# A change to a kernel

A Trainium2 kernel in Tile. Each change is traced through the code before it is run; then its result is given, and at the end why.

## The inputs

From the reference program:

~~~python
D_MODEL = 1024
BATCH = 1
SEQ = 2048
DEPTH = 1
DEC_BATCH = 1
DEC_SEQ = 64
PAST_LEN = 512
CHUNK = 64
D_PLE = 256
D_A = 1024
CONV_W = 3
H_B = 8
K_B = 128
V_B = 128
D_B = H_B * V_B
SPLIT_SIZES = (D_A, D_A, D_A, D_A, H_B * K_B, H_B * K_B, D_B, D_B, D_MODEL, D_MODEL)
N_IN = 4 * D_A + 2 * H_B * K_B + 2 * D_B + 2 * D_MODEL
EPS = 1e-6
QK_SCALE = K_B ** -0.5
kernel_name = 'hybrid_shortconv_hgrn2_stream_step'
_drawn_inputs = setup_inputs
def setup_inputs(seed: int = 0) -> dict:
    key = jax.random.key(seed)
    ks = jax.random.split(key, 20)
    nrm = jax.random.normal
    f32 = jnp.float32
    return {
        'x_prompt': nrm(ks[0], (BATCH, SEQ, D_MODEL), f32),
        'x_sample': nrm(ks[1], (DEC_BATCH, DEC_SEQ, D_MODEL), f32),
        'state_conv': nrm(ks[2], (DEPTH, DEC_BATCH, CONV_W - 1, D_A), f32),
        'state_hgrn': 0.5 * nrm(ks[3], (DEPTH, DEC_BATCH, H_B, K_B, V_B), f32),
        'p_prompt': nrm(ks[4], (DEPTH, BATCH, SEQ, D_PLE), f32),
        'p_sample': nrm(ks[5], (DEPTH, DEC_BATCH, DEC_SEQ, D_PLE), f32),
        'w_in': nrm(ks[6], (DEPTH, D_MODEL, N_IN), f32) * D_MODEL ** -0.5,
        'conv_w': nrm(ks[7], (DEPTH, CONV_W, D_A), f32) * CONV_W ** -0.5,
        'lb_raw': 0.1 * nrm(ks[8], (DEPTH + 1, H_B * K_B), f32),
        'g_pre': 1.0 + 0.05 * nrm(ks[9], (DEPTH, D_MODEL), f32),
        'g_onorm': 1.0 + 0.05 * nrm(ks[10], (DEPTH, D_B), f32),
        'w_a_out': nrm(ks[11], (DEPTH, D_A, D_MODEL), f32) * D_A ** -0.5,
        'w_b_out': nrm(ks[12], (DEPTH, D_B, D_MODEL), f32) * D_B ** -0.5,
        'w_o': nrm(ks[13], (DEPTH, D_MODEL, D_MODEL), f32) * D_MODEL ** -0.5,
        'g_post': 1.0 + 0.05 * nrm(ks[14], (DEPTH, D_MODEL), f32),
        'g_ple': 1.0 + 0.05 * nrm(ks[15], (DEPTH, D_MODEL), f32),
        'w_ple_gate': nrm(ks[16], (DEPTH, D_MODEL, D_MODEL), f32) * D_MODEL ** -0.5,
        'w_ple_proj': nrm(ks[17], (DEPTH, D_PLE, D_MODEL), f32) * D_PLE ** -0.5,
    }
def setup_inputs(seed=0):
    import zlib
    import numpy as np
    out = dict(_drawn_inputs(seed))
    spreads = {}
    factors = {'g_ple': 8.0}
    for name, (base, spread) in spreads.items():
        noise = np.random.default_rng([zlib.crc32(name.encode()), seed]).standard_normal(out[name].shape)
        drawn = base * np.exp(spread * noise) if base else spread * noise
        out[name] = __import__('jax').numpy.asarray(drawn.astype(out[name].dtype))
    for name, factor in factors.items():
        out[name] = (out[name] * factor).astype(out[name].dtype)
    return out
~~~

## The kernel

This version passes the check below. Lines that stand in the diff are not repeated here, as marked.

~~~python
# ... lines 1 to 4 stand in the diff
from concourse.masks import make_identity
from concourse._compat import with_exitstack
F32 = mybir.dt.float32
F32R = mybir.dt.float32r
I32 = mybir.dt.int32
AF = mybir.ActivationFunctionType
ALU = mybir.AluOpType
PSUM = bass.MemoryType.PSUM
P = 128
D = 1024
KB = D // P
NH = 8
CH = 64
SEQ = 2048
DEC = 64
TOK = SEQ + DEC
PLE = 256
EPS = 1e-6
QK_SCALE = 128 ** -0.5
VA, BA, CA, ZA, QQ, FF, IV, ZB, GA, GB = range(10)
W_A, W_B, W_O, W_G = 80, 88, 96, 104
# ... lines 26 to 53 stand in the diff
def hybrid_step(
    ctx: ExitStack,
    tc: tile.TileContext,
    x_tok: bass.AP,
    x_fm: bass.AP,
    p_fm: bass.AP,
    w_blk: bass.AP,
    w_ple: bass.AP,
    vecs: bass.AP,
    hist0: bass.AP,
    s0: bass.AP,
    y_fm: bass.AP,
    conv_p: bass.AP,
    conv_s: bass.AP,
    hgrn_p: bass.AP,
    hgrn_s: bass.AP,
):
# ... lines 71 to 83 stand in the diff
    uid = [0]
    def nm(s):
# ... lines 86 to 92 stand in the diff
    ident = const.tile([P, P], F32, tag="ident", name="ident")
    make_identity(nc, ident)
    ones = const.tile([P, 1], F32, tag="ones", name="ones")
    V.memset(ones, 1.0)
    mhalf = const.tile([P, 1], F32, tag="mhalf", name="mhalf")
    V.memset(mhalf, -0.5)
    caus = const.tile([P, P], I32, tag="caus", name="caus")
    tri = rt(P)
# ... lines 101 to 107 stand in the diff
    for i in range(2):
        t = const.tile([P, NT, P], F32, tag=f"att{i}", name=f"att{i}")
        V.memset(t, 0.0)
        atts.append(t)
    vec = const.tile([P, 9, KB], F32, tag="vec", name="vec")
    G.dma_start(vec, vecs)
    g_pre, g_on, g_post, g_ple = (vec[:, i, :] for i in range(4))
    cw = [vec[:, 4 + i, :] for i in range(3)]
    lb0, lb1 = vec[:, 7, :], vec[:, 8, :]
    lbt = const.tile([P, 4, KB], F32, tag="lbt", name="lbt")
    lb, omlb, nomlb = lbt[:, 0, :], lbt[:, 1, :], lbt[:, 2, :]
    tmp = lbt[:, 3, :]
    V.tensor_tensor(tmp, lb0, lb1, ALU.max)
    V.tensor_tensor(lb, lb0, tmp, ALU.subtract)
    V.tensor_tensor(omlb, lb1, tmp, ALU.subtract)
    A.activation(lb, lb, AF.Exp)
    A.activation(omlb, omlb, AF.Exp)
    V.tensor_tensor(tmp, lb, omlb, ALU.add)
    V.reciprocal(tmp, tmp)
    V.tensor_tensor(lb, lb, tmp, ALU.mult)
    V.tensor_scalar(omlb, lb, -1.0, 1.0, ALU.mult, ALU.add)
    V.tensor_scalar(nomlb, lb, 1.0, -1.0, ALU.mult, ALU.add)
    hist_p = const.tile([P, KB, 2], F32, tag="histp", name="hist_p")
# ... lines 131 to 137 stand in the diff
        else:
            V.tensor_copy(hi, src)
        (V if lo_eng == "dve" else G).tensor_tensor(lo, src, hi.bitcast(F32), ALU.subtract)
    def big_tile(slot):
        return big.tile([P, 2, KB, TB], F32R, tag=slot, name=nm(slot))
    def load_w(idx):
        parts = []
        for hf in range(2):
            raw = wp.tile([P, 4, P], F32, tag="raw", name=nm("raw"), bufs=3)
            SP.dma_start(raw, w_blk[idx, hf])
            hi = wp.tile([P, 4, P], F32R, tag="hi", name=nm("hi"))
            lo = wp.tile([P, 4, P], F32R, tag="lo", name=nm("lo"))
            with tc.high_priority():
# ... lines 151 to 157 stand in the diff
        hi, lo = w[k // 4]
        whi, wlo = hi[:, k % 4, :], lo[:, k % 4, :]
        T.matmul(ps, whi, act[:, 0, k, c], start=k == 0, stop=False)
        T.matmul(ps, whi, act[:, 1, k, c], start=False, stop=False)
        last[0] = T.matmul(ps, wlo, act[:, 0, k, c], start=False, stop=k == KB - 1).ins
    def gemm_ps(s):
        return psg.tile([P, 512], F32, tag="pg", name=nm("pg"))[:, : s["n"]]
    def cols_of(s):
        return slice(s["off"], s["off"] + s["n"])
    def gemm(idx, act, segs):
        w = load_w(idx)
        outs = []
        for s in segs:
            ps = gemm_ps(s)
# ... lines 172 to 177 stand in the diff
        pss = [gemm_ps(s) for _ in idxs]
        for ps, w in zip(pss, ws):
            for k in range(KB - 1):
                mm3(ps, w, act, k, cols_of(s))
        with placed():
            for ps, w in zip(pss, ws):
                mm3(ps, w, act, KB - 1, cols_of(s))
        return pss
    def tiles_of(n):
        return [(i, i * P, min(P, n - i * P)) for i in range((n + P - 1) // P)]
    def rstd_of(ms_ap, out_ap, scale):
        V.tensor_scalar(out_ap, ms_ap, scale, EPS, ALU.mult, ALU.add)
        shape = [out_ap.shape[0], out_ap.shape[1]]
        G.tensor_tensor(out_ap, out_ap, mhalf[: shape[0], :].to_broadcast(shape), ALU.pow)
    def spread(cols, n):
        pb = ps_attn()
        with placed():
            for i, o, ln in tiles_of(n):
                T.matmul(
                    pb[:, o : o + ln], cols[:ln, i : i + 1].to_broadcast([ln, P]), ident[:ln, :ln], start=True, stop=True
                )
        r = rt(n)
        A.copy(r, pb[:, :n])
        return r
    def col_rstd(acc, n):
        pc = ps_attn()
        cols = small.tile([P, NT], F32, tag="cols", name=nm("cols"))
        with placed():
            for i, o, ln in tiles_of(n):
                T.matmul(pc[:ln, i : i + 1], acc[:, o : o + ln], ones, start=True, stop=True)
        nf = n // P
        if nf:
            rstd_of(pc[:, :nf], cols[:, :nf], 1.0 / D)
        if n % P:
            rstd_of(pc[: n % P, nf : nf + 1], cols[: n % P, nf : nf + 1], 1.0 / D)
        return cols
    def prenorm(segs, h):
        for s in segs:
            n = s["n"]
            cols = small.tile([P, NT], F32, tag="cols", name=nm("cols"))
# ... lines 218 to 224 stand in the diff
                rstd_of(sc[:ln, 0:1], cols[:ln, i : i + 1], 1.0 / D)
            s["cols"] = cols
        yield
        for s in segs:
            n = s["n"]
            rs = spread(s["cols"], n)
            c = slice(s["off"], s["off"] + n)
            for k in range(KB):
                xk = rt(n)
                SP.dma_start(xk, x_fm[k * P : (k + 1) * P, s["t0"] : s["t0"] + n])
# ... lines 235 to 503 stand in the diff
            evac(1, pss[1:])
            j0 = 2
        else:
            j0 = 0
        for j in range(j0, KB):
# ... lines 509 to 526 stand in the diff
        rs = spread(cols, n)
        for j in range(KB):
            t = rt(n)
            V.scalar_tensor_tensor(t, xo[:, j, c], g_ple[:, j : j + 1], rs, ALU.mult, ALU.mult)
            split(t, h2[:, 0, j, c], h2[:, 1, j, c])
    def load_p(segs):
        ph = []
        for s in segs:
            n = s["n"]
            row = []
# ... lines 537 to 566 stand in the diff
            yield
    def run(gen, n=None):
        got = None
        for i, got in enumerate(gen):
            if n is not None and i + 1 == n:
                break
# ... lines 573 to 606 stand in the diff
                run(out, 1)
# ... lines 608 to 635 stand in the diff
    import numpy as np
    import concourse.bacc as bacc
    from concourse.bass_utils import run_bass_kernel_spmd
    i = {k: np.asarray(v) for k, v in inputs.items()}
# ... lines 640 to 647 stand in the diff
    vecs = np.stack(rows).reshape(9, KB, P).transpose(2, 0, 1)
    arrays = dict(
        x_tok=x,
        x_fm=x.T,
        p_fm=p.T,
        w_blk=w,
        w_ple=blocked(i["w_ple_proj"][0]),
        vecs=vecs,
        hist0=i["state_conv"][0, 0].reshape(2, KB, P).transpose(2, 1, 0),
        s0=i["state_hgrn"][0, 0],
    )
    arrays = {k: np.ascontiguousarray(v) for k, v in arrays.items()}
    outs = dict(y_fm=(D, TOK), conv_p=(P, KB, 2), conv_s=(P, KB, 2), hgrn_p=(NH, P, P), hgrn_s=(NH, P, P))
    nc = bacc.Bacc("TRN2", target_bir_lowering=False, num_devices=1)
    args = {k: nc.dram_tensor(k, a.shape, mybir.dt.from_np(a.dtype), kind="ExternalInput").ap() for k, a in arrays.items()}
    args |= {k: nc.dram_tensor(k, s, F32, kind="ExternalOutput").ap() for k, s in outs.items()}
    with tile.TileContext(nc) as tc:
        hybrid_step(tc, **args)
    r = run_bass_kernel_spmd(nc, [arrays], core_ids=[0]).results[0]
# ... lines 667 to 670 stand in the diff
~~~

## The check

Each version is built for the chip and then run in the instruction-level simulator with its race detector on. The run must end, and the outputs must be finite and agree with the reference within bounds. A version can fail by a data race, a semaphore race, a deadlock, NaN or inf, wrong values, a read of memory that it has not written, or a refusal by the build. The simulator fills memory that was never written with NaN and refuses most reads of bytes that still belong to an earlier tile. Tile gives a tile its slot at its first write; tiles of one tag take their slots in the order in which the code first writes them, while other ready work may be reordered; a deadlock over slots is found when the kernel is built.

## Change 1, to the kernel above

~~~diff
--- before.py
+++ after.py
@@ -1,4 +1,5 @@
 from contextlib import ExitStack, nullcontext
+from functools import partial
 import concourse.bass as bass
 import concourse.tile as tile
 from concourse import mybir
@@ -26,28 +27,28 @@
 LEAD = (1, 1, 5, 1)
 REST = 3
 PRE = 5
-TAIL = (1, 1, 3, 1)
-BLOCKS = [[512], [512], [512], [320, 256]]
+RING = 15
+TAIL = (1, 1, 4, 1)
+TAIL2 = (1, 1, 3, 1)
+CUT = 512
+BLOCKS = [[288, 288], [512], [512], [512]]
 def plan():
     out, t0 = [], 0
     for sizes in BLOCKS:
-        segs, off = [], 0
-        for n in sizes:
-            g, runs, o = [], [], 0
-            n_p = max(0, min(n, SEQ - t0))
-            while o < n_p:
-                ln = min(2 * CH, n_p - o)
-                g.append(dict(off=o, len=ln, sample=False, first=t0 + o == 0))
-                o += ln
-            if n_p:
-                runs.append((0, n_p, False))
-            if n > n_p:
-                g.append(dict(off=n_p, len=n - n_p, sample=True, first=False))
-                runs.append((n_p, n - n_p, True))
-            segs.append(dict(t0=t0, off=off, n=n, groups=g, runs=runs, last=t0 <= SEQ - 1 < t0 + n))
-            t0 += n
-            off += n
-        out.append(segs)
+        n = sum(sizes)
+        segs = [dict(t0=t0 + sum(sizes[:i]), off=sum(sizes[:i]), n=w) for i, w in enumerate(sizes)]
+        runs, groups = [], []
+        for lo, hi, sample in ((0, CUT, False), (CUT, CUT + DEC, True), (CUT + DEC, TOK, False)):
+            a, b = max(lo, t0) - t0, min(hi, t0 + n) - t0
+            if a < b:
+                runs.append((a, b - a, sample))
+                for o in range(a, b, 2 * CH):
+                    groups.append(dict(off=o, len=min(2 * CH, b - o), sample=sample, first=t0 + o == 0))
+        npair = sum(g["len"] == 2 * CH for g in groups)
+        assert all(g["len"] == 2 * CH for g in groups[:npair])
+        parts = [groups[i : i + 4] for i in range(0, npair, 4)] + [[g] for g in groups[npair:]]
+        out.append(dict(t0=t0, n=n, segs=segs, runs=runs, npair=npair, parts=parts, groups=groups, last=t0 + n == TOK))
+        t0 += n
     assert t0 == TOK
     return out
 @with_exitstack
@@ -71,13 +72,12 @@
     nc = tc.nc
     V, A, G, T, SP = nc.vector, nc.scalar, nc.gpsimd, nc.tensor, nc.sync
     blocks = plan()
-    TB = max(sum(s["n"] for s in b) for b in blocks)
-    NS = max(s["n"] for b in blocks for s in b)
-    NT = (NS + P - 1) // P
+    TB = max(b["n"] for b in blocks)
+    NT = 4
     const = ctx.enter_context(tc.tile_pool(name="const", bufs=1))
     big = ctx.enter_context(tc.tile_pool(name="big", bufs=1))
     wp = ctx.enter_context(tc.tile_pool(name="wp", bufs=4))
-    ring = ctx.enter_context(tc.tile_pool(name="ring", bufs=18))
+    ring = ctx.enter_context(tc.tile_pool(name="ring", bufs=RING))
     small = ctx.enter_context(tc.tile_pool(name="small", bufs=4))
     psg = ctx.enter_context(tc.tile_pool(name="psg", bufs=5, space=PSUM))
     psa = ctx.enter_context(tc.tile_pool(name="psa", bufs=3, space=PSUM))
@@ -86,7 +86,7 @@
         uid[0] += 1
         return f"{s}_{uid[0]}"
     def rt(n=None):
-        t = ring.tile([P, NS + 4], F32, tag="r", name=nm("r"))
+        t = ring.tile([P, TB + 4], F32, tag="r", name=nm("r"))
         return t if n is None else t[:, :n]
     def ps_attn():
         return psa.tile([P, 512], F32, tag="pa", name=nm("pa"))
@@ -101,7 +101,7 @@
     G.memset(tri, 1.0)
     G.affine_select(out=tri, in_=tri, pattern=[[1, P]], compare_op=ALU.is_ge, fill=0.0, base=0, channel_multiplier=-1)
     V.tensor_copy(caus, tri)
-    keep = const.tile([P, NS], F32, tag="keep", name="keep")
+    keep = const.tile([P, TB], F32, tag="keep", name="keep")
     V.memset(keep, 1.0)
     V.memset(keep.rearrange("p (c t) -> p c t", t=CH)[:, :, 0:1], 0.0)
     atts = []
@@ -131,7 +131,7 @@
     V.memset(hist_p, 0.0)
     hist_s = const.tile([P, KB, 2], F32, tag="hists", name="hist_s")
     G.dma_start(hist_s, hist0)
-    state = const.tile([P, NH, P], F32, tag="state", name="state")
+    states = [None] * NH
     def split(src, hi, lo, hi_eng="act", lo_eng="dve"):
         if hi_eng == "act":
             A.copy(hi, src)
@@ -151,7 +151,7 @@
                 split(raw, hi, lo)
             parts.append((hi, lo))
         return parts
-    last = [None]
+    last, hooks = [None], []
     def placed():
         return tc.issue_after(last[0]) if last[0] is not None else nullcontext()
     def mm3(ps, w, act, k, c):
@@ -172,6 +172,8 @@
             for k in range(KB):
                 mm3(ps, w, act, k, cols_of(s))
             outs.append(ps)
+            if hooks:
+                hooks.pop(0)()
         return outs
     def gemm_late(idxs, act, s):
         ws = [load_w(i) for i in idxs]
@@ -218,7 +220,7 @@
             for i, o, ln in tiles_of(n):
                 sc = small.tile([P, 2], F32, tag="ss2", name=nm("ss2"))
                 for hf in range(2):
-                    xt = wp.tile([P, 512], F32, tag="raw", name=nm("xt"), bufs=3)
+                    xt = rt(512)
                     SP.dma_start(xt[:ln], x_tok[s["t0"] + o : s["t0"] + o + ln, hf * 512 : hf * 512 + 512])
                     A.activation(xt[:ln], xt[:ln], AF.Square, accum_out=sc[:ln, hf : hf + 1])
                 V.tensor_tensor(sc[:ln, 0:1], sc[:ln, 0:1], sc[:ln, 1:2], ALU.add)
@@ -235,269 +237,225 @@
                 V.scalar_tensor_tensor(xk, xk, g_pre[:, k : k + 1], rs, ALU.mult, ALU.mult)
                 split(xk, h[:, 0, k, c], h[:, 1, k, c])
                 yield
-    def path_a(segs, h, a, js):
-        for j in js:
-            p_c = gemm(CA * 8 + j, h, segs)
-            cs = []
-            for s, ps in zip(segs, p_c):
-                t = rt(s["n"])
-                A.copy(t, ps)
-                cs.append(t)
+    def path_a(bl, h, a):
+        segs, n = bl["segs"], bl["n"]
+        for j in range(KB):
+            ct = rt(n)
+            for s, ps in zip(segs, gemm(CA * 8 + j, h, segs)):
+                A.copy(ct[:, cols_of(s)], ps)
             yield
-            p_v = gemm(VA * 8 + j, h, segs)
-            cv = []
-            for s, ps, ct in zip(segs, p_v, cs):
-                u = rt()
-                pos = 0
-                conv = rt(s["n"])
-                for o, ln, smp in s["runs"]:
-                    hist = hist_s if smp else hist_p
-                    G.tensor_copy(u[:, pos : pos + 2], hist[:, j, :])
-                    V.tensor_tensor(u[:, pos + 2 : pos + 2 + ln], ps[:, o : o + ln], ct[:, o : o + ln], ALU.mult)
-                    G.tensor_copy(hist[:, j, :], u[:, pos + ln : pos + ln + 2])
-                    d = conv[:, o : o + ln]
-                    V.tensor_scalar(d, u[:, pos : pos + ln], cw[0][:, j : j + 1], None, ALU.mult)
-                    for w in (1, 2):
-                        V.scalar_tensor_tensor(d, u[:, pos + w : pos + w + ln], cw[w][:, j : j + 1], d, ALU.mult, ALU.add)
-                    pos += ln + 2
-                cv.append(conv)
+            u, conv = rt(), rt(n)
+            pos = [r[0] + 2 * i for i, r in enumerate(bl["runs"])]
+            hists = [hist_s if r[2] else hist_p for r in bl["runs"]]
+            for q, hist in zip(pos, hists):
+                G.tensor_copy(u[:, q : q + 2], hist[:, j, :])
+            for s, ps in zip(segs, gemm(VA * 8 + j, h, segs)):
+                for (o, ln, _), q in zip(bl["runs"], pos):
+                    lo, hi = max(o, s["off"]), min(o + ln, s["off"] + s["n"])
+                    if lo < hi:
+                        V.tensor_tensor(
+                            u[:, q + 2 + lo - o : q + 2 + hi - o], ps[:, lo - s["off"] : hi - s["off"]], ct[:, lo:hi], ALU.mult
+                        )
+            for (o, ln, _), q, hist in zip(bl["runs"], pos, hists):
+                d = conv[:, o : o + ln]
+                A.mul(d, u[:, q : q + ln], cw[0][:, j : j + 1])
+                for w in (1, 2):
+                    V.scalar_tensor_tensor(d, u[:, q + w : q + w + ln], cw[w][:, j : j + 1], d, ALU.mult, ALU.add)
+                G.tensor_copy(hist[:, j, :], u[:, q + ln : q + ln + 2])
             yield
-            p_z = gemm(ZA * 8 + j, h, segs)
-            zs = []
-            for s, ps in zip(segs, p_z):
-                t = rt(s["n"])
-                A.activation(t, ps, AF.Sigmoid)
-                V.tensor_tensor(t, ps, t, ALU.mult)
-                zs.append(t)
+            z = rt(n)
+            for s, ps in zip(segs, gemm(ZA * 8 + j, h, segs)):
+                A.activation(z[:, cols_of(s)], ps, AF.Sigmoid)
+                V.tensor_tensor(z[:, cols_of(s)], ps, z[:, cols_of(s)], ALU.mult)
             yield
-            p_b = gemm(BA * 8 + j, h, segs)
-            for s, ps, z, conv in zip(segs, p_b, zs, cv):
-                c = slice(s["off"], s["off"] + s["n"])
-                V.tensor_tensor(z, ps, z, ALU.mult)
-                V.tensor_tensor(conv, z, conv, ALU.mult)
-                split(conv, a[:, 0, j, c], a[:, 1, j, c])
+            for s, ps in zip(segs, gemm(BA * 8 + j, h, segs)):
+                V.tensor_tensor(z[:, cols_of(s)], ps, z[:, cols_of(s)], ALU.mult)
+            V.tensor_tensor(conv, z, conv, ALU.mult)
+            split(conv, a[:, 0, j, :n], a[:, 1, j, :n])
             yield
-    def gates(segs, h, idx):
-        sg = []
-        for s, ps in zip(segs, gemm(idx, h, segs)):
-            t = rt(s["n"])
+    def gates(bl, h, idx):
+        t = rt(bl["n"])
+        for s, ps in zip(bl["segs"], gemm(idx, h, bl["segs"])):
+            A.activation(t[:, cols_of(s)], ps, AF.Sigmoid)
+        return t
+    def chunks(t):
+        return t.rearrange("p (c t) -> p c t", t=CH)
+    def head_prep(bl, h, hd):
+        segs, n, npair = bl["segs"], bl["n"], bl["npair"]
+        nch, np1, np3 = n // CH, npair * P, npair * 3 * CH
+        sf, lg, b, eq = rt(n), rt(n), rt(n), rt(n)
+        for s, ps in zip(segs, gemm(FF * 8 + hd, h, segs)):
+            A.activation(sf[:, cols_of(s)], ps, AF.Sigmoid)
+        A.activation(lg, sf, AF.Ln, bias=lb[:, hd : hd + 1], scale=omlb[:, hd : hd + 1])
+        V.tensor_scalar(sf, sf, nomlb[:, hd : hd + 1], omlb[:, hd : hd + 1], ALU.mult, ALU.add)
+        V.tensor_tensor_scan(b, keep[:, :n], lg, 0.0, ALU.mult, ALU.add)
+        ref = chunks(b)[:, :, CH // 2 - 1 : CH // 2]
+        V.tensor_tensor(chunks(lg), chunks(b), ref.to_broadcast([P, nch, CH]), ALU.subtract)
+        qc = small.tile([P, 2, TB // CH], F32, tag="qc", name=nm("qc"))
+        f, r = qc[:, 0, :nch], qc[:, 1, :nch]
+        A.activation(r, ref.rearrange("p c o -> p (c o)"), AF.Exp)
+        A.activation(eq, lg, AF.Exp)
+        A.activation(lg, lg, AF.Exp, scale=-1.0)
+        V.tensor_tensor(f[:, 1:nch], r[:, 1:nch], chunks(eq)[:, : nch - 1, CH - 1], ALU.mult)
+        V.tensor_copy(f[:, 0:1], r[:, 0:1])
+        for g in bl["groups"]:
+            if g["sample"]:
+                c = g["off"] // CH
+                V.tensor_copy(f[:, c : c + 1], r[:, c : c + 1])
+        ke = ring.tile([P, TB // P * 3 * CH + CH], F32, tag="ke", name=nm("ke"), bufs=2)
+        ke4 = ke[:, :np3].rearrange("p (g c t) -> p g c t", c=3, t=CH)
+        f1, f2 = f[:, 0 : 2 * npair : 2], f[:, 1 : 2 * npair : 2]
+        def pairs(t):
+            return t[:, :np1].rearrange("p (g c t) -> p g c t", c=2, t=CH)
+        V.tensor_tensor(ke4[:, :, 0:3:2, :], pairs(sf), pairs(lg), ALU.mult)
+        V.tensor_tensor(ke4[:, :, 1, :], ke4[:, :, 0, :], f2.unsqueeze(2).to_broadcast([P, npair, CH]), ALU.mult)
+        V.tensor_tensor(f2, f2, f1, ALU.mult)
+        if n > np1:
+            V.tensor_tensor(ke[:, np3 : np3 + n - np1], sf[:, np1:n], lg[:, np1:n], ALU.mult)
+        yield
+        qe, qx = rt(n), rt(n)
+        for s, ps in zip(segs, gemm(QQ * 8 + hd, h, segs)):
+            t = qe[:, cols_of(s)]
             A.activation(t, ps, AF.Sigmoid)
-            sg.append(t)
-        return sg
-    def head_prep(segs, h, hd):
-        p_f = gemm(FF * 8 + hd, h, segs)
-        st = []
-        for s, ps in zip(segs, p_f):
-            n, nch = s["n"], s["n"] // CH
-            d = dict()
-            sf = rt(n)
-            A.activation(sf, ps, AF.Sigmoid)
-            lg = rt(n)
-            A.activation(lg, sf, AF.Ln, bias=lb[:, hd : hd + 1], scale=omlb[:, hd : hd + 1])
-            V.tensor_scalar(sf, sf, nomlb[:, hd : hd + 1], omlb[:, hd : hd + 1], ALU.mult, ALU.add)
-            b = rt(n)
-            V.tensor_tensor_scan(b, keep[:, :n], lg, 0.0, ALU.mult, ALU.add)
-            b3 = b.rearrange("p (c t) -> p c t", t=CH)
-            ref = b3[:, :, CH // 2 - 1 : CH // 2]
-            lg3 = lg.rearrange("p (c t) -> p c t", t=CH)
-            V.tensor_tensor(lg3, b3, ref.to_broadcast([P, nch, CH]), ALU.subtract)
-            qc = small.tile([P, 2, NS // CH], F32, tag="qc", name=nm("qc"))
-            r = qc[:, 1, :nch]
-            A.activation(r, ref.rearrange("p c o -> p (c o)"), AF.Exp)
-            eq = rt(n)
-            A.activation(eq, lg, AF.Exp)
-            A.activation(lg, lg, AF.Exp, scale=-1.0)
-            eq3 = eq.rearrange("p (c t) -> p c t", t=CH)
-            f = qc[:, 0, :nch]
-            if nch > 1:
-                V.tensor_tensor(f[:, 1:nch], r[:, 1:nch], eq3[:, : nch - 1, CH - 1], ALU.mult)
-            V.tensor_copy(f[:, 0:1], r[:, 0:1])
-            for g in s["groups"]:
-                if g["sample"] and g["off"]:
-                    c = g["off"] // CH
-                    V.tensor_copy(f[:, c : c + 1], r[:, c : c + 1])
-            npair = sum(g["len"] == P for g in s["groups"])
-            np3 = npair * 3 * CH
-            ke = ring.tile([P, NS // P * 3 * CH], F32, tag="ke", name=nm("ke"), bufs=2)
-            pr = slice(0, npair * P)
-            pair4 = lambda t: t[:, pr].rearrange("p (g c t) -> p g c t", c=2, t=CH)
-            ke4 = ke[:, :np3].rearrange("p (g c t) -> p g c t", c=3, t=CH)
-            if npair:
-                V.tensor_tensor(ke4[:, :, 0:3:2, :], pair4(sf), pair4(lg), ALU.mult)
-                f2 = f[:, 1 : 2 * npair : 2].unsqueeze(2)
-                V.tensor_tensor(ke4[:, :, 1, :], ke4[:, :, 0, :], f2.to_broadcast([P, npair, CH]), ALU.mult)
-                V.tensor_tensor(f[:, 1 : 2 * npair : 2], f[:, 1 : 2 * npair : 2], f[:, 0 : 2 * npair : 2], ALU.mult)
-            if n > npair * P:
-                V.tensor_tensor(ke[:, np3 : np3 + n - npair * P], sf[:, npair * P : n], lg[:, npair * P : n], ALU.mult)
-            d.update(eq=eq, eq3=eq3, f=f, ke=ke, np3=np3, npair=npair)
-            st.append(d)
-        yield st
-        p_q = gemm(QQ * 8 + hd, h, segs)
-        for s, ps, d in zip(segs, p_q, st):
-            n, nch = s["n"], s["n"] // CH
-            sq = rt(n)
-            A.activation(sq, ps, AF.Sigmoid)
-            V.scalar_tensor_tensor(sq, ps, QK_SCALE, sq, ALU.mult, ALU.mult)
-            V.tensor_tensor(sq, sq, d["eq"], ALU.mult)
-            qx = rt(n)
-            V.tensor_tensor(
-                qx.rearrange("p (c t) -> p c t", t=CH),
-                sq.rearrange("p (c t) -> p c t", t=CH),
-                d["f"].unsqueeze(2).to_broadcast([P, nch, CH]),
-                ALU.mult,
-            )
-            d.update(qe=sq, qx=qx)
-        yield
-        p_v = gemm(IV * 8 + hd, h, segs)
-        for s, ps, d in zip(segs, p_v, st):
-            vt = rt(s["n"])
-            A.copy(vt, ps)
-            d["vt"] = vt
-        yield
-        p_z = gemm(ZB * 8 + hd, h, segs)
-        zs = []
-        for s, ps in zip(segs, p_z):
-            t = rt(s["n"])
+            V.scalar_tensor_tensor(t, ps, QK_SCALE, t, ALU.mult, ALU.mult)
+        V.tensor_tensor(qe, qe, eq, ALU.mult)
+        V.tensor_tensor(chunks(qx), chunks(qe), f.unsqueeze(2).to_broadcast([P, nch, CH]), ALU.mult)
+        yield
+        vt = rt(n)
+        for s, ps in zip(segs, gemm(IV * 8 + hd, h, segs)):
+            A.copy(vt[:, cols_of(s)], ps)
+        yield
+        z = rt(n)
+        for s, ps in zip(segs, gemm(ZB * 8 + hd, h, segs)):
+            t = z[:, cols_of(s)]
             A.activation(t, ps, AF.Sigmoid)
             V.tensor_tensor(t, ps, t, ALU.mult)
-            zs.append(t)
-        yield zs
+        yield dict(eq=eq, f=f, ke=ke, np1=np1, np3=np3, qe=qe, qx=qx, vt=vt, z=z, last=bl["last"])
     cnt = [0]
     def cols3(t, nt):
         return t[:, : nt * P].rearrange("p (g c) -> p g c", c=P)
-    def head_attn(segs, hd, st):
-        outs = []
-        for s, d in zip(segs, st):
-            gs = s["groups"]
-            nt = len(gs)
-            npair = d["npair"]
-            ke, np3, qe, qx = d["ke"], d["np3"], d["qe"], d["qx"]
-            def ke_cols(i, g, part):
-                if g["len"] == P:
-                    b0 = i * 3 * CH
-                    return ke[:, b0 : b0 + CH] if part == 0 else ke[:, b0 + CH : b0 + 3 * CH]
-                b0 = np3 + g["off"] - npair * P
+    def head_attn(gs, d, hd, ob):
+        nt, ln = len(gs), gs[0]["len"]
+        o0, n = gs[0]["off"], nt * ln
+        ke, qe, z = d["ke"], d["qe"], d["z"]
+        def tile3():
+            if nt == 1:
+                return small.tile([P, 1, P], F32, tag="one", name=nm("one"))
+            return cols3(rt(), nt)
+        def ke_cols(g, both):
+            if ln == CH:
+                b0 = d["np3"] + g["off"] - d["np1"]
                 return ke[:, b0 : b0 + CH]
-            spans = []
-            if npair:
-                spans.append((slice(0, npair), P))
-            for i in range(npair, nt):
-                spans.append((slice(i, i + 1), CH))
-            p_k, p_v = ps_attn(), ps_attn()
+            b0 = g["off"] // P * 3 * CH
+            return ke[:, b0 + CH : b0 + 3 * CH] if both else ke[:, b0 : b0 + CH]
+        p_k, p_v = ps_attn(), ps_attn()
+        with placed():
             for i, g in enumerate(gs):
-                T.transpose(p_k[: g["len"], i * P : i * P + P], ke_cols(i, g, 1), ident)
-                T.transpose(p_v[: g["len"], i * P : i * P + P], d["vt"][:, g["off"] : g["off"] + g["len"]], ident)
-            kt, vt = cols3(rt(), nt), cols3(rt(), nt)
-            for sl, ln in spans:
-                A.copy(kt[:ln, sl, :], cols3(p_k, nt)[:ln, sl, :])
-                V.tensor_copy(vt[:ln, sl, :], cols3(p_v, nt)[:ln, sl, :])
-            p_a = ps_attn()
-            att = atts[cnt[0] % 2]
-            cnt[0] += 1
+                T.transpose(p_k[:ln, i * P : i * P + P], ke_cols(g, True), ident)
+            for i, g in enumerate(gs):
+                T.transpose(p_v[:ln, i * P : i * P + P], d["vt"][:, g["off"] : g["off"] + ln], ident)
+        kt, v = tile3(), tile3()
+        A.copy(kt[:ln], cols3(p_k, nt)[:ln])
+        A.copy(v[:ln], cols3(p_v, nt)[:ln])
+        p_a = ps_attn()
+        att = atts[cnt[0] % len(atts)]
+        cnt[0] += 1
+        with placed():
             for i, g in enumerate(gs):
                 o = g["off"]
-                T.matmul(p_a[:CH, i * P : i * P + CH], ke_cols(i, g, 0), qe[:, o : o + CH], start=True, stop=True)
-                if g["len"] == P:
-                    T.matmul(p_a[:, i * P + CH : i * P + P], ke_cols(i, g, 1), qe[:, o + CH : o + P], start=True, stop=True)
-            pa3 = cols3(p_a, nt)
-            for sl, ln in spans:
-                k = sl.stop - sl.start
-                V.copy_predicated(att[:CH, sl, :ln], caus[:CH, :ln].unsqueeze(1).to_broadcast([CH, k, ln]), pa3[:CH, sl, :ln])
+                T.matmul(p_a[:CH, i * P : i * P + CH], ke_cols(g, False), qe[:, o : o + CH], start=True, stop=True)
                 if ln == P:
-                    V.copy_predicated(
-                        att[CH:, sl, CH:], caus[CH:, CH:].unsqueeze(1).to_broadcast([CH, k, CH]), pa3[CH:, sl, CH:]
-                    )
-            p_u = ps_attn()
+                    T.matmul(p_a[:, i * P + CH : i * P + P], ke_cols(g, True), qe[:, o + CH : o + P], start=True, stop=True)
+        pa3 = cols3(p_a, nt)
+        V.copy_predicated(att[:CH, :nt, :ln], caus[:CH, :ln].unsqueeze(1).to_broadcast([CH, nt, ln]), pa3[:CH, :, :ln])
+        if ln == P:
+            V.copy_predicated(att[CH:, :nt, CH:], caus[CH:, CH:].unsqueeze(1).to_broadcast([CH, nt, CH]), pa3[CH:, :, CH:])
+        yield
+        p_u = ps_attn()
+        with placed():
+            for i in range(nt):
+                T.matmul(p_u[:, i * P : i * P + P], kt[:ln, i, :], v[:ln, i, :], start=True, stop=True)
+        ss = tile3()
+        prevs = []
+        sample = gs[0]["sample"]
+        if sample:
+            cur = small.tile([P, P], F32, tag="s0", name=nm("s0"), bufs=2)
+            G.dma_start(cur, s0[hd])
+        else:
+            cur = states[hd]
+        for i, g in enumerate(gs):
+            u = p_u[:, i * P : i * P + P]
+            c = (g["off"] + ln) // CH - 1
+            if g["first"]:
+                prevs.append(None)
+                V.tensor_copy(ss[:, i, :], u)
+            else:
+                prevs.append(cur)
+                V.scalar_tensor_tensor(ss[:, i, :], cur, d["f"][:, c : c + 1], u, ALU.mult, ALU.add)
+            cur = ss[:, i, :]
+        end = small.tile([P, P], F32, tag="state", name=nm("state"), bufs=NH + 2)
+        V.tensor_scalar(end, cur, d["eq"][:, c * CH + CH - 1 : c * CH + CH], None, ALU.mult)
+        if sample:
+            G.dma_start(hgrn_s[hd], end)
+        else:
+            states[hd] = end
+            if d["last"]:
+                G.dma_start(hgrn_p[hd], end)
+        yield
+        p_o = ps_attn()
+        with placed():
             for i, g in enumerate(gs):
-                ln = g["len"]
-                T.matmul(p_u[:, i * P : i * P + P], kt[:ln, i, :], vt[:ln, i, :], start=True, stop=True)
-            ss = cols3(rt(), nt)
-            prev = []
-            cur = state[:, hd, :]
-            for i, g in enumerate(gs):
-                u = p_u[:, i * P : i * P + P]
-                if g["sample"]:
-                    cur = small.tile([P, P], F32, tag="s0", name=nm("s0"), bufs=2)
-                    G.dma_start(cur, s0[hd])
-                prev.append(None if g["first"] else cur)
-                c = (g["off"] + g["len"]) // CH - 1
-                if g["first"]:
-                    V.tensor_copy(ss[:, i, :], u)
-                else:
-                    V.scalar_tensor_tensor(ss[:, i, :], cur, d["f"][:, c : c + 1], u, ALU.mult, ALU.add)
-                cur = ss[:, i, :]
-                end = i + 1 == nt or gs[i + 1]["sample"]
-                if g["sample"]:
-                    fin = small.tile([P, P], F32, tag="sf", name=nm("sf"), bufs=2)
-                    V.tensor_scalar(fin, cur, d["eq3"][:, c, CH - 1 : CH], None, ALU.mult)
-                    G.dma_start(hgrn_s[hd], fin)
-                elif end:
-                    d["fin"] = (cur, d["eq3"][:, c, CH - 1 : CH])
-            p_o = ps_attn()
-            for i, g in enumerate(gs):
-                ln, o = g["len"], g["off"]
+                o = g["off"]
                 dst = p_o[:ln, i * P : i * P + P]
-                T.matmul(dst, att[:ln, i, :ln], vt[:ln, i, :], start=True, stop=prev[i] is None)
-                if prev[i] is not None:
-                    T.matmul(dst, qx[:, o : o + ln], prev[i], start=False, stop=True)
-            if "fin" in d:
-                V.tensor_scalar(state[:, hd, :], d["fin"][0], d["fin"][1], None, ALU.mult)
-            if s["last"]:
-                G.dma_start(hgrn_p[hd], state[:, hd, :])
-            on = cols3(rt(), nt)
-            ms = small.tile([P, NT], F32, tag="cols", name=nm("ms"))
-            po3 = cols3(p_o, nt)
-            for sl, ln in spans:
-                k = sl.stop - sl.start
-                A.activation(on[:ln, sl, :], po3[:ln, sl, :], AF.Square)
-                V.tensor_reduce(ms[:ln, sl], on[:ln, sl, :], axis=mybir.AxisListType.X, op=ALU.add)
-                rstd_of(ms[:ln, sl], ms[:ln, sl], 1.0 / P)
-                V.tensor_tensor(on[:ln, sl, :], po3[:ln, sl, :], ms[:ln, sl].unsqueeze(2).to_broadcast([ln, k, P]), ALU.mult)
-            outs.append(on)
-        return outs
-    def head_out(segs, hd, ons, zs, ob):
-        for s, on, z in zip(segs, ons, zs):
-            n = s["n"]
-            p_t = ps_attn()
-            with placed():
-                for i, g in enumerate(s["groups"]):
-                    ln = g["len"]
-                    T.transpose(p_t[:, g["off"] : g["off"] + ln], on[:ln, i, :], ident[:ln, :ln])
-            V.scalar_tensor_tensor(z, p_t[:, :n], g_on[:, hd : hd + 1], z, ALU.mult, ALU.mult)
-            c = slice(s["off"], s["off"] + n)
-            split(z, ob[:, 0, hd, c], ob[:, 1, hd, c])
-    def path_b(segs, h, ob):
-        prev = None
+                T.matmul(dst, att[:ln, i, :ln], v[:ln, i, :], start=True, stop=prevs[i] is None)
+                if prevs[i] is not None:
+                    T.matmul(dst, d["qx"][:, o : o + ln], prevs[i], start=False, stop=True)
+        on = tile3()
+        ms = small.tile([P, NT], F32, tag="cols", name=nm("ms"))
+        po3 = cols3(p_o, nt)
+        A.activation(on[:ln], po3[:ln], AF.Square)
+        V.tensor_reduce(ms[:ln, :nt], on[:ln], axis=mybir.AxisListType.X, op=ALU.add)
+        rstd_of(ms[:ln, :nt], ms[:ln, :nt], 1.0 / P)
+        V.tensor_tensor(on[:ln], po3[:ln], ms[:ln, :nt].unsqueeze(2).to_broadcast([ln, nt, P]), ALU.mult)
+        yield
+        p_t = ps_attn()
+        with placed():
+            for i in range(nt):
+                T.transpose(p_t[:, i * ln : i * ln + ln], on[:ln, i, :], ident[:ln, :ln])
+        c = slice(o0, o0 + n)
+        V.scalar_tensor_tensor(z[:, c], p_t[:, :n], g_on[:, hd : hd + 1], z[:, c], ALU.mult, ALU.mult)
+        split(z[:, c], ob[:, 0, hd, c], ob[:, 1, hd, c])
+        yield
+    def path_b(bl, h, ob):
+        sg, d = [], None
+        def fills():
+            for j in range(4):
+                sg.append(gates(bl, h, GB * 8 + j))
+                yield
         for hd in range(NH + 1):
-            steps = head_prep(segs, h, hd) if hd < NH else iter(())
-            st = next(steps, None)
-            if hd == NH:
-                sg = [gates(segs, h, GB * 8)]
-            if prev:
-                ons = head_attn(segs, hd - 1, prev[0])
-            if hd == NH:
-                sg.append(gates(segs, h, GB * 8 + 1))
-            next(steps, None)
-            next(steps, None)
-            if prev:
-                head_out(segs, hd - 1, ons, prev[1], ob)
-            zs = next(steps, None)
-            prev = (st, zs)
-        sg.append(gates(segs, h, GB * 8 + 2))
+            if d:
+                attn = [head_attn(gs, d, hd - 1, ob) for gs in bl["parts"]]
+                hooks.extend(partial(next, g) for _ in range(4) for g in attn)
+            for d in head_prep(bl, h, hd) if hd < NH else fills():
+                pass
+            assert not hooks
         return sg
-    def sum_squares(j, src, acc, n):
+    def sum_squares(j, src, acc, n, eng):
         if j == 0:
             A.activation(acc, src, AF.Square)
         else:
             sq = rt(n)
             A.activation(sq, src, AF.Square)
-            V.tensor_tensor(acc, acc, sq, ALU.add)
-    def final_out(segs, mg, xo):
+            eng.tensor_tensor(acc, acc, sq, ALU.add)
+    def final_out(segs, mg, xo, end):
         accs = [rt(s["n"]) for s in segs]
         def evac(j, pss):
             for s, ps, acc in zip(segs, pss, accs):
-                V.tensor_copy(xo[:, j, cols_of(s)], ps)
-                sum_squares(j, ps, acc, s["n"])
+                if end:
+                    A.copy(xo[:, j, cols_of(s)], ps)
+                else:
+                    V.tensor_copy(xo[:, j, cols_of(s)], ps)
+                sum_squares(j, ps, acc, s["n"], V)
         if len(segs) == 1:
             pss = gemm_late([W_O, W_O + 1], mg, segs[0])
             evac(0, pss[:1])
@@ -509,18 +467,21 @@
             yield accs
             evac(j, gemm(W_O + j, mg, segs))
         yield accs
-    def final_norm(s, xo, acc, h2):
+    def final_norm(s, xo, acc, h2, eng):
         n, c = s["n"], cols_of(s)
         cols = col_rstd(acc, n)
-        yield
-        rs = spread(cols, n)
-        acc2 = rt(n)
+        xs = []
         for j in range(KB):
             xk = rt(n)
             SP.dma_start(xk, x_fm[j * P : (j + 1) * P, s["t0"] : s["t0"] + n])
+            xs.append(xk)
+        yield
+        rs = spread(cols, n)
+        acc2 = rt(n)
+        for j, xk in enumerate(xs):
             V.scalar_tensor_tensor(xo[:, j, c], xo[:, j, c], g_post[:, j : j + 1], rs, ALU.mult, ALU.mult)
             V.tensor_tensor(xo[:, j, c], xo[:, j, c], xk, ALU.add)
-            sum_squares(j, xo[:, j, c], acc2, n)
+            sum_squares(j, xo[:, j, c], acc2, n, eng)
         yield
         cols = col_rstd(acc2, n)
         yield
@@ -537,30 +498,33 @@
             for k in range(2):
                 raw = rt(n)
                 SP.dma_start(raw, p_fm[k * P : (k + 1) * P, s["t0"] : s["t0"] + n])
-                hi = ring.tile([P, NS + 4], F32R, tag="r", name=nm("phi"))[:, :n]
-                lo = ring.tile([P, NS + 4], F32R, tag="r", name=nm("plo"))[:, :n]
+                hi = ring.tile([P, TB + 4], F32R, tag="r", name=nm("phi"))[:, :n]
+                lo = ring.tile([P, TB + 4], F32R, tag="r", name=nm("plo"))[:, :n]
                 split(raw, hi, lo)
                 row.append((hi, lo))
             ph.append(row)
         return ph
-    def final_gate(segs, xo, h2, ph):
+    def ple(j, segs, ph):
+        raw = wp.tile([P, 4, P], F32, tag="raw", name=nm("raw"), bufs=3)[:, :2, :]
+        SP.dma_start(raw, w_ple[j])
+        whi = wp.tile([P, 4, P], F32R, tag="hi", name=nm("hi"))[:, :2, :]
+        wlo = wp.tile([P, 4, P], F32R, tag="lo", name=nm("lo"))[:, :2, :]
+        with tc.high_priority():
+            split(raw, whi, wlo)
+        for s, row in zip(segs, ph):
+            pp = gemm_ps(s)
+            for k, (hi, lo) in enumerate(row):
+                T.matmul(pp, whi[:, k, :], hi, start=k == 0, stop=False)
+                T.matmul(pp, whi[:, k, :], lo, start=False, stop=False)
+                last[0] = T.matmul(pp, wlo[:, k, :], hi, start=False, stop=k == 1).ins
+            yield pp
+    def final_gate(segs, xo, h2, pps):
         for j in range(KB):
             p_g = gemm(W_G + j, h2, segs)
-            raw = wp.tile([P, 4, P], F32, tag="raw", name=nm("raw"), bufs=3)[:, :2, :]
-            SP.dma_start(raw, w_ple[j])
-            whi = wp.tile([P, 4, P], F32R, tag="hi", name=nm("hi"))[:, :2, :]
-            wlo = wp.tile([P, 4, P], F32R, tag="lo", name=nm("lo"))[:, :2, :]
-            split(raw, whi, wlo)
-            for s, ps, row in zip(segs, p_g, ph):
-                n = s["n"]
-                c = slice(s["off"], s["off"] + n)
+            for s, ps, pp in zip(segs, p_g, pps(j)):
+                n, c = s["n"], cols_of(s)
                 t = rt(n)
                 A.activation(t, ps, AF.Sigmoid)
-                pp = psg.tile([P, 512], F32, tag="pg", name=nm("pg"))[:, :n]
-                for k, (hi, lo) in enumerate(row):
-                    T.matmul(pp, whi[:, k, :], hi, start=k == 0, stop=False)
-                    T.matmul(pp, whi[:, k, :], lo, start=False, stop=False)
-                    T.matmul(pp, wlo[:, k, :], hi, start=False, stop=k == 1)
                 V.tensor_tensor(t, pp, t, ALU.mult)
                 V.tensor_tensor(t, t, xo[:, j, c], ALU.add)
                 SP.dma_start(y_fm[j * P : (j + 1) * P, s["t0"] : s["t0"] + n], t)
@@ -573,34 +537,34 @@
         return got
     slots = ["X", "Y"]
     h = big_tile(slots[0])
-    run(prenorm(blocks[0], h))
+    run(prenorm(blocks[0]["segs"], h))
     a = big_tile("Z")
-    lead = path_a(blocks[0], h, a, range(KB))
-    for bi, segs in enumerate(blocks):
+    lead = path_a(blocks[0], h, a)
+    for bi, bl in enumerate(blocks):
+        segs, n = bl["segs"], bl["n"]
         run(lead)
         m = big.tile([P, KB, TB], F32, tag="M", name=nm("m"))
         for j in range(KB):
-            sg = gates(segs, h, GA * 8 + j)
-            for s, t, ps in zip(segs, sg, gemm(W_A + j, a, segs)):
-                V.tensor_tensor(m[:, j, cols_of(s)], ps, t, ALU.mult)
+            sg = gates(bl, h, GA * 8 + j)
+            for s, ps in zip(segs, gemm(W_A + j, a, segs)):
+                V.tensor_tensor(m[:, j, cols_of(s)], ps, sg[:, cols_of(s)], ALU.mult)
         ob = big_tile(slots[1])
-        sgs = path_b(segs, h, ob)
+        sgs = path_b(bl, h, ob)
         mg = big_tile("Z")
         for j in range(KB):
-            sg = sgs[j] if j < len(sgs) else gates(segs, h, GB * 8 + j)
-            for s, t, ps in zip(segs, sg, gemm(W_B + j, ob, segs)):
-                c = cols_of(s)
-                V.tensor_tensor(t, ps, t, ALU.mult)
-                V.tensor_tensor(t, t, m[:, j, c], ALU.add)
-                split(t, mg[:, 0, j, c], mg[:, 1, j, c])
+            sg = sgs[j] if j < len(sgs) else gates(bl, h, GB * 8 + j)
+            for s, ps in zip(segs, gemm(W_B + j, ob, segs)):
+                V.tensor_tensor(sg[:, cols_of(s)], ps, sg[:, cols_of(s)], ALU.mult)
+            V.tensor_tensor(sg, sg, m[:, j, :n], ALU.add)
+            split(sg, mg[:, 0, j, :n], mg[:, 1, j, :n])
         xo = big.tile([P, KB, TB], F32, tag="M", name=nm("xo"))
         h2 = big_tile(slots[0])
         slots.reverse()
-        if bi + 1 < len(blocks):
+        if not bl["last"]:
             h = big_tile(slots[0])
-            pre = prenorm(blocks[bi + 1], h)
+            pre = prenorm(blocks[bi + 1]["segs"], h)
             run(pre, 1)
-            out = final_out(segs, mg, xo)
+            out = final_out(segs, mg, xo, False)
             accs = run(out, 1)
             for _ in range(PRE):
                 run(pre, 2)
@@ -608,28 +572,39 @@
             run(pre)
             run(out)
             a = big_tile("Z")
-            lead = path_a(blocks[bi + 1], h, a, range(KB))
-            norms = [final_norm(s, xo, acc, h2) for s, acc in zip(segs, accs)]
+            lead = path_a(blocks[bi + 1], h, a)
+            norms = [final_norm(s, xo, acc, h2, V) for s, acc in zip(segs, accs)]
             ph = load_p(segs)
             for n in LEAD:
                 run(lead, n)
                 for g in norms:
                     run(g, 1)
             run(lead, REST)
-            run(final_gate(segs, xo, h2, ph))
+            run(final_gate(segs, xo, h2, partial(ple, segs=segs, ph=ph)))
         else:
-            s0, s1 = segs
-            acc0 = run(final_out([s0], mg, xo))[0]
-            out1 = final_out([s1], mg, xo)
-            acc1 = run(out1, 1)[0]
-            gate0, gate1 = (final_gate([s], xo, h2, load_p([s])) for s in segs)
-            for fill, s, acc in ((out1, s0, acc0), (gate0, s1, acc1)):
-                g = final_norm(s, xo, acc, h2)
-                for n in TAIL:
-                    run(fill, n)
-                    run(g, 1)
-                run(fill)
-            run(gate1)
+            (s,) = segs
+            acc = run(final_out(segs, mg, xo, True))[0]
+            half = s["n"] // 2
+            hs = [dict(t0=s["t0"] + o, off=s["off"] + o, n=half) for o in (0, half)]
+            norms = [final_norm(q, xo, acc[:, q["off"] : q["off"] + half], h2, G) for q in hs]
+            pp = big.tile([P, KB, TB], F32, tag=slots[0], name=nm("pp"))
+            ph = load_p(segs)
+            def ple_all():
+                for j in range(KB):
+                    for ps in ple(j, segs, ph):
+                        A.copy(pp[:, j, : s["n"]], ps)
+                    yield
+            fill = ple_all()
+            for i, n in enumerate(TAIL):
+                run(fill, n)
+                run(norms[0], 1)
+            run(fill)
+            gate = [final_gate([q], xo, h2, lambda j, q=q: [pp[:, j, cols_of(q)]]) for q in hs]
+            for n in TAIL2:
+                run(gate[0], n)
+                run(norms[1], 1)
+            run(gate[0])
+            run(gate[1])
     G.dma_start(conv_p, hist_p)
     G.dma_start(conv_s, hist_s)
 def kernel(**inputs):
@@ -640,8 +615,10 @@
     def blocked(w):
         k, n = w.shape
         return w.reshape(k // P, P, n // P, P).transpose(2, 1, 0, 3)
-    x = np.concatenate([i["x_prompt"][0], i["x_sample"][0]], 0)
-    p = np.concatenate([i["p_prompt"][0, 0], i["p_sample"][0, 0]], 0)
+    def tokens(prompt, sample):
+        return np.concatenate([prompt[:CUT], sample, prompt[CUT:]], 0)
+    x = tokens(i["x_prompt"][0], i["x_sample"][0])
+    p = tokens(i["p_prompt"][0, 0], i["p_sample"][0, 0])
     w = np.concatenate([blocked(i[k][0]) for k in ("w_in", "w_a_out", "w_b_out", "w_o", "w_ple_gate")], 0)
     w = w.reshape(-1, P, 2, 4, P).transpose(0, 2, 1, 3, 4)
     rows = [i[k][0] for k in ("g_pre", "g_onorm", "g_post", "g_ple")] + list(i["conv_w"][0]) + list(i["lb_raw"])
@@ -667,4 +644,5 @@
     y = np.ascontiguousarray(r["y_fm"].T)
     conv = [np.ascontiguousarray(r[k].transpose(2, 1, 0)).reshape(1, 1, 2, D) for k in ("conv_p", "conv_s")]
     st = [r[k].reshape(1, 1, NH, P, P) for k in ("hgrn_p", "hgrn_s")]
-    return y[:SEQ].reshape(1, SEQ, D), y[SEQ:].reshape(1, DEC, D), conv[0], st[0], conv[1], st[1]
+    xp = np.concatenate([y[:CUT], y[CUT + DEC :]], 0).reshape(1, SEQ, D)
+    return xp, y[CUT : CUT + DEC].reshape(1, DEC, D), conv[0], st[0], conv[1], st[1]
~~~

### Trace

1. Hunks in order.
- Constants: `RING = 15`, `CUT = 512`, `BLOCKS = [[288, 288], [512], [512], [512]]`; `plan` makes block-wide runs, groups and `parts`.
- `TB` = 576, `NT = 4`; tag "r" goes from 18 slots of `NS + 4` to 15 of `TB + 4`; `keep` is [P, 576].
- `state` becomes the list `states`; `hooks` is popped in `gemm`, once per segment.
- `prenorm`: `xt` moves to tag "r".
- `path_a`, `gates`, `head_prep`: block-wide "r" tiles; "ke" is [P, 832].
- `head_attn` becomes a four-stage generator with tags "one" (4 slots), "state" (10), "s0"; `path_b` drives it by hooks.
- `sum_squares` takes `eng`; `final_out` evacuates on ScalarE when `end`.
- `final_norm` loads eight `xs` before its first yield.
- `ple` is split out of `final_gate`.
- Main loop: last block in halves, `pp` in tag `slots[0]`.
- Host: sample tokens sit at 512..575.

2. Plan. Block 0 has n = 576, runs (0,512) and (512,64,sample), four pair groups and one sample group, so two parts. Blocks 1 to 3 start at 576, 1088, 1600, each with one part. `u` needs 514 + 2 + 64 = 580 columns, which is `TB + 4`. The sample columns of `ke` are 768:832, the tile's width. The host output undoes the permutation.

3. SBUF per partition. big: X, Y, Z at 36864 and M at 18432 give 129024. "r": 15 × 2320 = 34800, against 18 × 2064 = 37152 before. "ke": 6656, was 6144. "state": 5120, replacing the 4096 const tile. "one" adds 2048, "sf" frees 1024, `keep` adds 256. Net change is about +460 bytes before padding. Total: 129024 + 34800 + 6656 + wp 22528 + small about 8500 + const about 8000 ≈ 209500, against about 212992. The margin is about 3.4 KiB; it fits.

4. Hooks. Block 0: 2 parts × 4 stages = 8 hooks, and four gemms × 2 segments pop 8. Other blocks: 4 and 4. `fills` runs four gemms. `assert not hooks` holds, and each generator has four yields. `for d in head_prep` rebinds `d` to None, but the generators took `d` as an argument.

5. Names. The new `(s,) = segs` branch no longer rebinds `s0`, so `s0[hd]` is the parameter. `for n in LEAD` overwrites `n` after its last use; each block rebinds it.

6. Tag "one" in block 0, sample part: `kt`, `v`, `ss`, `on` take all four slots, and all are released by stage 4 of that head. Tag "state": eight live states, plus a new `end`, plus the sample `end`, within 10.

7. PSUM "pa", 3 slots, block 0. Order: A1, B1, A2, B2 and so on. Stage 1 takes `p_k`, `p_v`, `p_a`, each read within the stage. `p_u`, `p_o` and `p_t` are also read within their own stage, so no slot is held for later code. The two-matmul group into `dst` closes before the next `start=True` in that bank.

8. `atts` with two parts. A1 takes one, B1 the other, with two per head, so block 0 has fixed roles: sample always uses `atts[1]`, region [:64, 0, :64]. A3 reads its `att` before the next head's A1. `copy_predicated` writes only causal positions; the lower-left zero block is never written. In later blocks `atts[1]` is fully rewritten on the causal positions.

9. Tag "r" in `path_b`, single part. Head hd−1 leaves `eq`, `qe`, `qx`, `vt`, `z` live (5). In `head_prep` the FF gemm pops stage 1 before `sf` is written: `kt`, `v`. Then `sf`, `lg`, `b`, `eq`; `ss`; `qe`, `qx`; `on`; `vt`; `z`. The peak is about 5 + 2 + 4 + 1 + 2 = 14 before releases, and releases come along the way. It stays within 15.

10. Tag "r" at the end of block 0, which now has two segments and is not the last block. `accs` holds 2 tiles until `col_rstd`. `ph = load_p(segs)` writes, per segment, two `hi` and two `lo`: 8 tiles, last read by `ple` inside `final_gate`, at the very end. Then `run(lead, 1)` writes `ct` of block 1, read only after the next VA gemm. Held so far: 8 + 1 + 2 = 11.

11. `run(norms[0], 1)`: `col_rstd(acc, n)` frees acc0, leaving 10. Then eight `xk = rt(n)` are written by `SP.dma_start`. Their reader is `V.tensor_tensor(xo[:, j, c], xo[:, j, c], xk, ALU.add)`, after `rs = spread(cols, n)`, and `rs` is itself an "r" tile written later in code. Even with acc1 also freed, the held set is 8 `ph` + `ct` = 9, so six slots remain for sixteen `xs` tiles (eight per segment, since `norms[1]` runs its first stage too).

12. Can any held tile be released? The first six `xs` need `rs`, whose first write comes after all sixteen `xs` in the tag's write order. The `ph` tiles need `ple`, whose matmuls take "pg" tiles written in code after the lead's gemms. Even if all eight `ph` and `ct` were gone, sixteen `xs` exceed 15 slots before `rs` of segment 0 gets one. The count alone closes the cycle: the sixteenth `xs` waits for a release, every release waits on `rs`, and `rs` waits behind the sixteenth `xs`.

13. The earlier form loaded each `xk` inside the loop after `rs`, so one was read as soon as written. The loop `for g in norms: run(g, 1)` stands unchanged and stops each generator at its first yield, which now follows the eight loads. `run` breaks after `i + 1 == n`, so no second stage is interleaved.

14. Remaining places. Blocks 1 and 2: 4 `ph` + `ct` + 8 `xs` = 13, then `u`, `conv` make 15 and `rs` a sixteenth; `ct` is freed by the VA products, so this is tight but moves. Last block: `pp` uses tag `slots[0]`, after the reverse the tag of `ob`, already read by the W_B gemms. `G` as `eng` adds two SBUF tiles, which is legal for GpSimd. `A.mul` with a [P, 1] operand is a pointer scale. `final_out` with `end` reads PSUM on ScalarE only. `A.copy(kt[:ln], …)` reads only written rows.

15. Weighing. The slot cycle of steps 10 to 12 holds on every schedule: sixteen `xs` tiles in a tag of 15 slots, all waiting on a later tile of the same tag. It is found at scheduling during the build, ahead of any simulation. A refusal for space or for an operand could come earlier, but step 3 fits and no illegal operand was found. The forecast is a deadlock over the "r" slots at the end of block 0.

Verdict before the run: it deadlocks (chance of passing: 3 in 100).

### Result

The version deadlocked.

~~~text
DeadlockException: Deadlock detected!
Tile r_1278_8351 (needed by I-8352, InstDMACopy from kernel.py::476) is waiting for a slot of tag 'r' of pool 'ring' (bufs=15); all of that tag's slots are held by phi_1251_8269, phi_1254_8275, phi_1257_8281, phi_1260_8287, plo_1252_8270, plo_1255_8276, plo_1258_8282, plo_1261_8288, r_1262_8291, r_1272_8339, r_1273_8341, r_1274_8343, r_1275_8345, r_1276_8347, r_1277_8349.
Tile pg_1358_8693 (needed by I-8694, InstMatmult from kernel.py::160) is waiting for a slot of tag 'pg' of pool 'psg' (bufs=5); all of that tag's slots are held by pg_1298_8395, pg_1326_8528, pg_1333_8567, pg_1341_8609, pg_1350_8650.
Tile hi_1392_8858 (needed by I-8860, InstTensorCopy from kernel.py::137) is waiting for a slot of tag 'hi' of pool 'wp' (bufs=4); all of that tag's slots are held by hi_1353_8683, hi_1356_8689, hi_1364_8740, hi_1367_8746.
Tile raw_1403_8903 (needed by I-8904, InstDMACopy from kernel.py::147) is waiting for a slot of tag 'raw' of pool 'wp' (bufs=3); all of that tag's slots are held by raw_1391_8856, raw_1394_8862, raw_1400_8897.
If the tiles on a line above must be live at the same time, raise bufs= for their tag or give some of them another tag.
  line 641, in kernel: with tile.TileContext(nc) as tc:
~~~

## Trying a fix

Steps 10 to 12 found this: the first message line counts four phi, four plo, `r_1262` (`ct`) and six loaded `xk`, so `r_1278` is the seventh. Block 0 needs loads after `rs`; one-segment blocks can keep the preload, by step 14.

~~~diff
--- before.py
+++ after.py
@@ -468,12 +468,12 @@
             evac(j, gemm(W_O + j, mg, segs))
         yield accs
-    def final_norm(s, xo, acc, h2, eng):
+    def final_norm(s, xo, acc, h2, eng, early=True):
         n, c = s["n"], cols_of(s)
         cols = col_rstd(acc, n)
-        xs = []
-        for j in range(KB):
+        def load_x(j):
             xk = rt(n)
             SP.dma_start(xk, x_fm[j * P : (j + 1) * P, s["t0"] : s["t0"] + n])
-            xs.append(xk)
+            return xk
+        xs = [load_x(j) for j in range(KB)] if early else map(load_x, range(KB))
         yield
         rs = spread(cols, n)
@@ -574,5 +574,5 @@
             a = big_tile("Z")
             lead = path_a(blocks[bi + 1], h, a)
-            norms = [final_norm(s, xo, acc, h2, V) for s, acc in zip(segs, accs)]
+            norms = [final_norm(s, xo, acc, h2, V, len(segs) == 1) for s, acc in zip(segs, accs)]
             ph = load_p(segs)
             for n in LEAD:
~~~

In block 0 the lazy `map` writes each `xk` after `rs` and reads it at once, so eight `ph`, `ct`, `u`, `conv`, `rs`, `acc2`, `xk` and `sq` make 15 even before `ct` is freed. Blocks 1 and 2 count at most 15 with `conv`; `ct` and `u` free slots for `rs` and `acc2`. The last block also stays within 15. Later blocks were never reached, so a hidden second fault is the main risk. Chance of passing: 77 in 100.

The patched version passed the check.

The run confirms that the slot cycle is gone and that blocks 1, 2 and 3 schedule with their eight early loads within 15 slots; the patched version was not run on a chip. The patch cures the fault for the check. It gives up the early `xk` loads in block 0 alone, where each load again follows `rs`. The forecast's 15 covers the first segment of block 0; the second relies on tiles already freed. The first build had reached block 1 in part, since `r_1262` is that block's `ct`; what it left unscheduled was the rest of blocks 0 and 1 and blocks 2 and 3.

## Why change 1 failed

The check's statement of Tile's order decides: tiles of one tag are first written in code order, so a tile that waits for a slot holds back every later tile of its tag. A reader that needs such a later tile can then free nothing. Before the change each `xk` was loaded after `rs`, inside the loop, and read at once, with 18 slots.

On a chip. The build stops while the instructions are being ordered, so no program exists and nothing reaches a chip.

The trace in hindsight. The verdict before the run was right, and steps 11 and 12 decided it.

Step 9's peak of 14 is not the count before releases: its sum leaves out `on`, `vt` and `z`, which its own list names and which bring it to 17. Fitting `path_b` into 15 slots therefore rests on the releases along the way.

To carry over. When first writes of a shared tag move earlier in the code, count every tile of that tag still held at each new write, across all interleaved generators. Where the slots run out, check whether every read that would free one waits, directly or through other tiles, for a later tile of the same tag.
